# A change to a kernel

A Trainium2 kernel in Tile for eight cores. Each change is traced through the code before it is run; then its result is given, and at the end why.

## The inputs

From the reference program:

~~~python
D_MODEL = 1024
BATCH = 1
SEQ = 256
DEPTH = 2
CONV_DIM = 512
CONV_WIDTH = 31
SB_HEADS = 8
SB_HEAD_DIM = 64
SB_DIM = SB_HEADS * SB_HEAD_DIM
SB_BLOCK = 128
GLA_HEADS = 4
GLA_DK = 128
GLA_DV = 128
GLA_KDIM = GLA_HEADS * GLA_DK
GLA_VDIM = GLA_HEADS * GLA_DV
GLA_GATE_RANK = 16
GLA_GATE_TAU = 16.0
GLA_CHUNK = 64
N_BRANCH = 3
IN_SIZES = (2 * CONV_DIM, 3 * SB_DIM, GLA_KDIM, GLA_KDIM, GLA_VDIM, GLA_VDIM, GLA_GATE_RANK, N_BRANCH * D_MODEL)
IN_COLS = 2 * CONV_DIM + 3 * SB_DIM + 2 * GLA_KDIM + 2 * GLA_VDIM + GLA_GATE_RANK + N_BRANCH * D_MODEL
D_FF = 2816
N_EXPERTS = 8
TOP_K = 2
D_FF_EXPERT = 3584
N_ADA = 6
EPS = 1e-6
kernel_name = 'hybrid_gated_conv_stickbreak_gla_moe'
_drawn_inputs = setup_float32
def setup_float32(seed: int = 0) -> dict:
    key = jax.random.key(0)
    ks = iter(jax.random.split(key, 40))
    def nrm(shape, scale):
        return jax.random.normal(next(ks), shape, jnp.float32) * scale
    def gain(shape):
        return 1.0 + nrm(shape, 0.02)
    L = DEPTH
    ND = (DEPTH + 1) // 2
    NM = DEPTH // 2
    return {
        'x': nrm((BATCH, SEQ, D_MODEL), 1.0),
        'c': nrm((BATCH, D_MODEL), 1.0),
        'ada_w': nrm((L, D_MODEL, N_ADA * D_MODEL), 0.5 * D_MODEL ** -0.5),
        'ada_b': nrm((L, N_ADA * D_MODEL), 0.02),
        'mix_pre_g': gain((L, D_MODEL)),
        'mix_post_g': gain((L, D_MODEL)),
        'ffn_pre_g': gain((L, D_MODEL)),
        'ffn_post_g': gain((L, D_MODEL)),
        'w_in': nrm((L, D_MODEL, IN_COLS), D_MODEL ** -0.5),
        'gla_a2': nrm((L, GLA_GATE_RANK, GLA_KDIM), GLA_GATE_RANK ** -0.5),
        'gla_a_b': nrm((L, GLA_KDIM), 0.02),
        'conv_dw': nrm((L, CONV_WIDTH, CONV_DIM), CONV_WIDTH ** -0.5),
        'conv_dw_b': nrm((L, CONV_DIM), 0.02),
        'conv_ln_g': gain((L, CONV_DIM)),
        'conv_ln_b': nrm((L, CONV_DIM), 0.02),
        'gla_norm_g': gain((L, GLA_VDIM)),
        'w_conv_out': nrm((L, CONV_DIM, D_MODEL), CONV_DIM ** -0.5),
        'w_sb_out': nrm((L, SB_DIM, D_MODEL), SB_DIM ** -0.5),
        'w_gla_out': nrm((L, GLA_VDIM, D_MODEL), GLA_VDIM ** -0.5),
        'w_o': nrm((L, D_MODEL, D_MODEL), D_MODEL ** -0.5),
        'ffn_w_gate': nrm((ND, D_MODEL, D_FF), D_MODEL ** -0.5),
        'ffn_w_up': nrm((ND, D_MODEL, D_FF), D_MODEL ** -0.5),
        'ffn_w_down': nrm((ND, D_FF, D_MODEL), D_FF ** -0.5),
        'router_w': nrm((NM, D_MODEL, N_EXPERTS), D_MODEL ** -0.5),
        'moe_w_gate': nrm((NM, N_EXPERTS, D_MODEL, D_FF_EXPERT), D_MODEL ** -0.5),
        'moe_w_up': nrm((NM, N_EXPERTS, D_MODEL, D_FF_EXPERT), D_MODEL ** -0.5),
        'moe_w_down': nrm((NM, N_EXPERTS, D_FF_EXPERT, D_MODEL), D_FF_EXPERT ** -0.5),
    }
def setup_float32(seed=0):
    import zlib
    import numpy as np
    out = dict(_drawn_inputs(seed))
    spreads = {}
    factors = {'mix_post_g': 2.83,
     'ffn_post_g': 4.062,
     'gla_a_b': 8.0,
     'conv_dw_b': 4.358,
     'conv_ln_g': 3.386,
     'gla_norm_g': 8.0}
    for name, (base, spread) in spreads.items():
        noise = np.random.default_rng([zlib.crc32(name.encode()), seed]).standard_normal(out[name].shape)
        drawn = base * np.exp(spread * noise) if base else spread * noise
        out[name] = __import__('jax').numpy.asarray(drawn.astype(out[name].dtype))
    for name, factor in factors.items():
        out[name] = (out[name] * factor).astype(out[name].dtype)
    return out
def setup_inputs():
    return {k: jnp.asarray(v).astype(jnp.bfloat16) for k, v in setup_float32(0).items()}
~~~

## The kernel

This version passes the check below. Parts that the changes do not touch are left out, as marked.

~~~python
from concourse import mybir
import concourse.bass as bass
F32 = mybir.dt.float32
BF = mybir.dt.bfloat16
H16 = mybir.dt.float16
AF = mybir.ActivationFunctionType
OP = mybir.AluOpType
AXL = mybir.AxisListType
AX = ("core_a", "core_b", "hbm")
HD = ("core_a", "core_b")
G8 = [list(range(8))]
EPS = 1e-6
def input_shard_spec():
    return {
        "ada_w": (None, None, AX),
        "ada_b": (None, AX),
        "gla_a2": (None, None, HD),
        "gla_a_b": (None, HD),
        "conv_dw": (None, None, AX),
        "conv_dw_b": (None, AX),
        "conv_ln_g": (None, AX),
        "conv_ln_b": (None, AX),
# ... lines 23 to 33 left out
    }
def bc_mid(ap, n):
    p, f = ap.shape
    return ap.unsqueeze(1).broadcast_to([p, n, f])
def bc_last(ap, n):
    p, f = ap.shape
    return ap.unsqueeze(2).broadcast_to([p, f, n])
def kernel(tc, ins, outs):
    nc = tc.nc
    V, A, P, PE = nc.vector, nc.scalar, nc.gpsimd, nc.tensor
# ... lines 44 to 46 left out
    cst = cst_cm.__enter__()
    wk_cm = tc.sbuf_pool(name="wk", bufs=1)
    wk = wk_cm.__enter__()
# ... lines 50 to 52 left out
    wp = wp_cm.__enter__()
    def ps(name, dt=F32, w=512):
        return psp.tile([128, w], dt, name=name, tag="bank")
    def dyn(w, base, width, stride):
        return w[:, bass.ds(pid * stride + base, width)].rearrange("(k p) f -> p k f", p=128)
    phase = [None, []]
    dep = mybir.DependencyInfo(mybir.DependencyClass.NoSync, mybir.DependencyReason.DATA)
    def ACT(o, i, f, **kw):
        r = A.activation(o, i, f, **kw)
        if f in (AF.Exp, AF.Ln, AF.Tanh) and phase[0] is not None:
            tc.add_manual_dep(r.ins, phase[0].ins.name, dep, reason="table phase")
            phase[1].append(r)
        return r
    def set_phase(nm):
        p = A.preload_act_table_set(nm)
        for r in phase[1]:
            tc.add_manual_dep(p.ins, r.ins.name, dep, reason="table phase")
        phase[0], phase[1] = p, []
    def sigmoid(o, x):
        V.tensor_scalar_max(o, x, -80.0)
        ACT(o, o, AF.Exp, scale=-1.0)
        ACT(o, o, AF.Ln, bias=1.0)
        ACT(o, o, AF.Exp, scale=-1.0)
    def sig_mul(o, e, x):
        V.tensor_scalar_add(e, e, 1.0)
        V.reciprocal(e, e)
        V.tensor_tensor(o, x, e, OP.mult)
    def rsqrt(o, i, eps, scale=1.0):
        ACT(o, i, AF.Ln, bias=eps, scale=scale)
        ACT(o, o, AF.Exp, scale=-0.5)
    set_phase("natural_log_exp_and_others")
    zer = cst.tile([8, 512], H16, name="zer")
    V.memset(zer[:], 0.0)
    epst = cst.tile([128, 3], F32, name="epst")
    for i, v in enumerate((EPS, 1024 * EPS, 128 * EPS)):
        V.memset(epst[:, i:i + 1], v)
    onesf = cst.tile([128, 128], F32, name="onesf")
    V.memset(onesf[:], 1.0)
    negones = cst.tile([128, 128], F32, name="negones")
    V.memset(negones[:], -1.0)
    idf = cst.tile([128, 128], F32, name="idf")
    P.affine_select(out=idf[:], in_=onesf[:], pattern=[[-1, 128]], compare_op=OP.is_equal, fill=0.0, base=0, channel_multiplier=1)
    idb = cst.tile([128, 128], BF, name="idb")
    V.tensor_copy(idb[:], idf[:])
    idh = cst.tile([128, 128], H16, name="idh")
    V.tensor_copy(idh[:], idf[:])
    msk = cst.tile([128, 128], F32, name="msk")
    P.affine_select(out=msk[:], in_=onesf[:], pattern=[[1, 128]], compare_op=OP.is_gt, fill=0.0, base=0, channel_multiplier=-1)
    mneg = cst.tile([128, 128], BF, name="mneg")
    V.tensor_scalar(mneg[:], msk[:], 30000.0, -30000.0, OP.mult, OP.add)
    nu = cst.tile([128, 128], F32, name="nu")
    P.affine_select(out=nu[:], in_=negones[:], pattern=[[-1, 128]], compare_op=OP.is_ge, fill=0.0, base=0, channel_multiplier=1)
    nuh = cst.tile([128, 128], H16, name="nuh")
    V.tensor_copy(nuh[:], nu[:])
    noh = cst.tile([128, 128], H16, name="noh")
    V.memset(noh[:], -1.0)
    mg = cst.tile([128, 128], F32, name="mg")
    P.affine_select(out=mg[:], in_=onesf[:], pattern=[[1, 128]], compare_op=OP.is_ge, fill=0.0, base=0, channel_multiplier=-1)
    P.memset(mg[0:64, 64:128], 0.0)
    smk = cst.tile([128, 256], F32, name="smk")
    V.memset(smk[:], 1.0)
    V.memset(smk[:].rearrange("p (n c) -> p n c", n=4)[:, :, 0:1], 0.0)
    sel = cst.tile([128, 2], F32, name="sel")
# ... lines 116 to 118 left out
    sel8 = cst.tile([128, 8, 2], F32, name="sel8")
# ... lines 120 to 122 left out
    selt = cst.tile([16, 128], F32, name="selt")
    V.tensor_copy(selt[:], pst[0:16, 0:128])
    ioi = cst.tile([128, 129], mybir.dt.int32, name="ioi")
    P.iota(ioi[:, 0:128], pattern=[[1, 128]], base=1, channel_multiplier=0)
    P.iota(ioi[:, 128:129], pattern=[[0, 1]], base=1, channel_multiplier=1)
    iof = cst.tile([128, 2, 128], H16, name="iof")
    V.tensor_copy(iof[:, 0, :], ioi[:, 0:128])
    V.tensor_scalar_add(iof[:, 1, :], iof[:, 0, :], 128.0)
    iop = cst.tile([128, 2], F32, name="iop")
    V.tensor_copy(iop[:, 0:1], ioi[:, 128:129])
    V.tensor_scalar_add(iop[:, 1:2], iop[:, 0:1], 128.0)
    selE = cst.tile([8, 8, 128], H16, name="selE")
    V.tensor_copy(selE[:], bc_last(idf[0:8, 0:8], 128))
    rowsA = cst.tile([20, 128], BF, name="rowsA")
    nc.sync.dma_start(out=rowsA[0:8, :], in_=ins["c"].rearrange("o (k p) -> (o k) p", p=128))
    nc.scalar.dma_start(out=rowsA[8:20, :], in_=ins["ada_b"].rearrange("l (k p) -> (l k) p", p=128))
    xt = wk.tile([128, 2, 1024], BF, name="xt", tag="pt")
    for j in range(2):
        nc.sync.dma_start(out=xt[:, j, :], in_=ins["x"][0, 128 * j:128 * j + 128, :])
    rows = cst.tile([64, 128], BF, name="rows")
    for i, n in enumerate(["mix_pre_g", "mix_post_g", "ffn_pre_g", "ffn_post_g"]):
        P.dma_start(out=rows[16 * i:16 * i + 16, :], in_=ins[n].rearrange("l (k p) -> (l k) p", p=128))
    rows2 = cst.tile([72, 128], BF, name="rows2")
    P.dma_start(out=rows2[0:62, 0:64], in_=ins["conv_dw"].rearrange("l j c -> (l j) c"))
    for i, n in enumerate(["conv_dw_b", "conv_ln_g", "conv_ln_b", "gla_norm_g"]):
        P.dma_start(out=rows2[62 + 2 * i:64 + 2 * i, 0:64], in_=ins[n][:, :])
    rows3 = cst.tile([2, 128], BF, name="rows3")
    P.dma_start(out=rows3[:], in_=ins["gla_a_b"][:, :])
    a2b = cst.tile([16, 2, 128], BF, name="a2b")
    P.dma_start(out=a2b[:], in_=ins["gla_a2"].rearrange("l r c -> r l c"))
    xo = wk.tile([32, 1024], BF, name="xo", tag="pr")
    nc.scalar.dma_start(out=xo[:], in_=ins["x"][0][bass.ds(pid * 32, 32), :])
    rwb = cst.tile([128, 8, 8], BF, name="rwb")
    adaw = [None, None]
    flight, depth = [], [6]
    sync_dep = mybir.DependencyInfo(mybir.DependencyClass.Sync, mybir.DependencyReason.DATA)
    def LD(out, in_):
        r = nc.sync.dma_start(out=out, in_=in_)
        if phase[0] is not None:
            if len(flight) >= depth[0]:
                tc.add_manual_dep(r.ins, flight[-depth[0]].ins.name, sync_dep, reason="few loads in flight")
            flight.append(r)
        return r
    NB = 12416
    def block():
        return wp.tile([128, NB], BF, name="blk", tag="blk", bufs=4)
    def part(b, o, *dims):
        n = 1
        for q in dims:
            n *= q
        v = b[:, o:o + n]
        if len(dims) == 2:
            return v.rearrange("p (a f) -> p a f", a=dims[0])
        return v.rearrange("p (a c f) -> p a c f", a=dims[0], c=dims[1])
    ablk = block()
    def load_ada(l):
        adaw[l] = part(ablk, 6144 * l, 8, 768)
        src = ins["ada_w"][l].rearrange("(k p) f -> p k f", p=128)
        for h in range(2):
            LD(adaw[l][:, 4 * h:4 * h + 4, :], src[:, 4 * h:4 * h + 4, :])
    W = [dict(), dict()]
    def load_mixer(l):
        w = ins["w_in"][l]
        d = W[l]
        hd = pid // 2
        d["b"] = block()
        d["n"] = 0
        def mk(nm, shape):
            n = 1
            for q in shape[1:]:
                n *= q
            d["n"] += n
            return part(d["b"], d["n"] - n, *shape[1:])
        d["mk"] = mk
        d["ag"] = mk("wag", [128, 8, 128])
        LD(d["ag"][:, :, 0:64], dyn(w, 0, 64, 64))
        LD(d["ag"][:, :, 64:128], dyn(w, 512, 64, 64))
        d["lr"] = mk("wlr", [128, 8, 80])
        LD(d["lr"][:, :, 0:64], dyn(w, 4096, 64, 64))
        LD(d["lr"][:, :, 64:80], w[:, 4608:4624].rearrange("(k p) f -> p k f", p=128))
        d["gk"] = mk("wgk", [128, 8, 128])
        LD(d["gk"][:], w[:, bass.ds(hd * 128 + 3072, 128)].rearrange("(k p) f -> p k f", p=128))
        d["gq"] = mk("wgq", [128, 8, 128])
        LD(d["gq"][:], w[:, bass.ds(hd * 128 + 2560, 128)].rearrange("(k p) f -> p k f", p=128))
        d["qk"] = mk("wqk", [128, 8, 128])
        LD(d["qk"][:, :, 0:64], dyn(w, 1024, 64, 64))
        LD(d["qk"][:, :, 64:128], dyn(w, 1536, 64, 64))
        d["v"] = mk("wv", [128, 8, 192])
        LD(d["v"][:, :, 0:64], dyn(w, 2048, 64, 64))
        LD(d["v"][:, :, 64:128], dyn(w, 3584, 64, 64))
        oth = hd * 256 + 64 - pid * 64
        oth = nc.s_assert_within(oth, 0, 448) if False else oth
        LD(d["v"][:, :, 128:192], w[:, bass.ds(nc.snap(oth + 3584, min_val=3584, max_val=4032), 64)].rearrange("(k p) f -> p k f", p=128))
        d["gt"] = mk("wgt", [128, 8, 3, 128])
        for c in range(3):
            LD(d["gt"][:, :, c, :], dyn(w, 4624 + 1024 * c, 128, 128))
    def load_outs(l):
        d = W[l]
        d["co"] = d["mk"]("wco", [128, 8, 128])
        src = ins["w_conv_out"][l].rearrange("(r c) f -> c r f", c=64)
        LD(d["co"][0:64], src)
        LD(d["co"][64:128], src)
        d["sg"] = d["mk"]("wsg", [128, 8, 128])
        LD(d["sg"][0:64], ins["w_sb_out"][l].rearrange("(r c) f -> c r f", c=64))
        LD(d["sg"][64:128], ins["w_gla_out"][l].rearrange("(r c) f -> c r f", c=64))
        d["o"] = d["mk"]("wo", [128, 8, 128])
        LD(d["o"][:], ins["w_o"][l].rearrange("(k p) f -> p k f", p=128))
    def load_ffn():
        d = W[0]
        fb = block()
        for n in ("gate", "up"):
            d[n] = part(fb, 2816 * (n == "up"), 8, 352)
            LD(d[n][:], ins["ffn_w_" + n][0].rearrange("(k p) f -> p k f", p=128))
        d["down"] = part(fb, 5632, 3, 1024)
        wd = ins["ffn_w_down"][0]
        LD(d["down"][:, 0:2, :], wd[0:256].rearrange("(k p) f -> p k f", p=128))
        LD(d["down"][0:96, 2, :], wd[256:352])
    MOE = []
    def load_moe(e):
        b = block()
        gu = part(b, 0, 8, 896)
        dn = part(b, 7168, 4, 1024)
        sg = ins["moe_w_gate"][0, e].rearrange("(k p) f -> p k f", p=128)
        su = ins["moe_w_up"][0, e].rearrange("(k p) f -> p k f", p=128)
        for h in range(2):
            ks = slice(4 * h, 4 * h + 4)
            LD(gu[:, ks, 0:448], sg[:, ks, :])
            LD(gu[:, ks, 448:512], su[:, ks, 384:448])
            LD(gu[:, ks, 512:896], su[:, ks, 0:384])
        wd = ins["moe_w_down"][0, e]
        LD(dn[:, 0:3, :], wd[0:384].rearrange("(k p) f -> p k f", p=128))
        LD(dn[0:64, 3, :], wd[384:448])
        return gu, dn
    load_ada(0)
    load_mixer(0)
    depth[0] = 2
    load_outs(0)
    load_ada(1)
    load_ffn()
    nc.sync.dma_start(out=rwb[:], in_=ins["router_w"][0].rearrange("(k p) e -> p k e", p=128))
    load_mixer(1)
    load_outs(1)
    for e in range(8):
        if e == 4:
            depth[0] = 6
        MOE.append(load_moe(e))
    vec = cst.tile([128, 84], F32, name="vec")
    prt = ps("rowsA_ps", BF, 128)
    PE.transpose(prt[:, 0:20], rowsA[:], idb[0:20, 0:20])
    V.tensor_copy(vec[:, 64:84], prt[:, 0:20])
    cT = vec[:, 64:72]
    ce = cst.tile([128, 8], F32, name="ce")
    ACT(ce[:], cT, AF.Exp, scale=-1.0)
    cond = cst.tile([128, 8], F32, name="cond")
    sig_mul(cond[:], ce[:], cT)
    chl = cst.tile([128, 8, 2], H16, name="chl")
# ... lines 279 to 282 left out
    V.tensor_copy(vec[:, 0:64], prt1[:, 0:64])
    def gather(ev, mine, pattern, kind="repeat"):
        with tc.collective(replica_groups=G8, shared_outs=[ev], sems=1) as cc:
            (r,) = cc.sems
            inc = cc.remote_dma_broadcast_einops(ev, mine, remote_sem=r, **{kind: pattern})
            cc.wait_inc(r, inc, acquire=[ev])
    a2f = cst.tile([16, 2, 128], F32, name="a2f")
    def late_vectors():
        def after(r):
            tc.add_manual_dep(r.ins, ADA0[0].ins.name, dep, reason="behind the first ada")
# ... lines 293 to 297 left out
        vec2 = cst.tile([128, 72], F32, name="vec2")
        V.tensor_copy(vec2[:], prt2[:, 0:72])
        nvec2 = cst.tile([128, 72], F32, name="nvec2")
        V.tensor_scalar_mul(nvec2[:], vec2[:], -1.0)
        gng = cst.tile([128, 2], F32, name="gng")
# ... lines 303 to 305 left out
    MOD = [None, None]
    def ada(l):
# ... lines 308 to 311 left out
        m0 = wk.tile([128, 6], F32, name=f"m0_{l}")
        V.reduce_sum(m0[:], pm[:, 0:12].rearrange("p (j t) -> p j t", t=2), axis=AXL.X)
        ADA0.append(V.tensor_add(m0[:], m0[:], vec[:, 72 + 6 * l:78 + 6 * l]))
        mod = cst.tile([128, 8, 6], F32, name=f"mod{l}")
# ... lines 316 to 321 left out
        for nm, sc, gi in (("am", 8, 0), ("af", 32, 2)):
            t = cst.tile([128, 8], F32, name=f"{nm}{l}")
            V.scalar_tensor_tensor(t[:], m[:, sc:sc + 8], 1.0, g(gi), OP.add, OP.mult)
            d[nm] = t[:]
            t2 = cst.tile([128, 8], F32, name=f"{nm}x{l}")
            V.tensor_scalar_mul(t2[:], t[:], 32.0)
            d[nm + "32"] = t2[:]
        for nm, sc, gi in (("gm", 16, 1), ("gf", 40, 3)):
            t = cst.tile([128, 8], F32, name=f"{nm}{l}")
# ... lines 331 to 333 left out
    ss = wk.tile([128, 2], F32, name="ss")
    xn = wk.tile([128, 2, 1024], F32, name="xn", tag="big")
    for j in range(2):
        ACT(xn[:, j, :], xt[:, j, :], AF.Square, accum_out=ss[:, j:j + 1])
    rs0 = wk.tile([128, 2], F32, name="rs0")
# ... lines 339 to 341 left out
    X = cst.tile([128, 8, 32], F32, name="X")
# ... lines 343 to 347 left out
    hT = wk.tile([128, 8, 8, 32], H16, name="hT", tag="hT", bufs=2)
# ... lines 349 to 354 left out
        pv = px[:, c0:c0 + 256].rearrange("p (r t) -> p r t", r=8)
# ... lines 356 to 360 left out
    def sub_norm(y, gp, a32, sh, l, nm, last=False):
        v = wk.tile([128, 4, 8, 32], F32, name="nv", tag="big")
        sr = wk.tile([128, 4, 32], F32, name="sr", tag="sr")
        def total(a, b):
            pn = ps(f"pn{a}_{nm}")
            V.reduce_sum(sr[:, a:b], v[:, a:b].rearrange("p i k t -> p i t k"), axis=AXL.X)
            PE.matmul(pn[:, 0:32 * (b - a)], lhsT=onesf[:], rhs=sr[:, a:b].rearrange("p i t -> p (i t)"), start=True, stop=True)
            return pn
        if not last:
            P.tensor_tensor(v[:, 3], X[:], X[:], OP.mult)
            pX = total(3, 4)
            sX = wk.tile([128, 32], F32, name="sX", tag="sX")
            A.copy(sX[:], pX[:, 0:32])
        ACT(v[:, 0], y, AF.Square)
        yg = wk.tile([128, 8, 32], F32, name="yg", tag="t1", bufs=2)
        V.tensor_tensor(yg[:], y, bc_last(gp, 32), OP.mult)
        pn = total(0, 1)
        if not last:
            ACT(v[:, 1], yg[:], AF.Square)
            V.scalar_tensor_tensor(v[:, 2], X[:], 2.0, yg[:], OP.mult, OP.mult)
            pn2 = total(1, 3)
        rs = wk.tile([128, 32], F32, name="rs", tag="rs", bufs=2)
        rsqrt(rs[:], pn[:, 0:32], epst[:, 1:2])
        if last:
            V.tensor_tensor(yg[:], yg[:], bc_mid(rs[:], 8), OP.mult)
            V.tensor_add(X[:], X[:], yg[:])
            return None
        s2 = wk.tile([128, 32], F32, name="s2", tag="rs2", bufs=2)
        s3 = wk.tile([128, 32], F32, name="s3", tag="rs3", bufs=2)
        V.tensor_tensor(s2[:], pn2[:, 0:32], rs[:], OP.mult)
        V.tensor_tensor(s2[:], s2[:], pn2[:, 32:64], OP.add)
        V.tensor_tensor(s2[:], s2[:], rs[:], OP.mult)
        V.tensor_tensor(s2[:], s2[:], sX[:], OP.add)
        V.tensor_scalar_max(s3[:], s2[:], 0.0)
        rs2 = wk.tile([128, 32], F32, name="rs2", tag="rs", bufs=2)
        rsqrt(rs2[:], s3[:], epst[:, 1:2])
        V.tensor_tensor(yg[:], yg[:], bc_mid(rs[:], 8), OP.mult)
        V.tensor_add(X[:], X[:], yg[:])
        xa = wk.tile([128, 8, 32], F32, name="xa", tag="t1", bufs=2)
        V.tensor_tensor(xa[:], X[:], bc_last(a32, 32), OP.mult)
        V.tensor_tensor(xa[:], xa[:], bc_mid(rs2[:], 8), OP.mult)
        h32 = wk.tile([128, 8, 32], F32, name="h32", tag="h32")
        ho = wk.tile([128, 256], H16, name="ho", tag="ho", bufs=2)
        V.tensor_tensor(ho[:].rearrange("p (k t) -> p k t", k=8), xa[:], bc_last(sh, 32), OP.add)
        if nm == "m1":
            V.tensor_tensor(h32[:], xa[:], bc_last(sh, 32), OP.add)
        return h32, ho
    def gather_h(hp):
        ho = hp[1]
        hh = wk.tile([128, 8, 8, 32], H16, name="hT", tag="hT", bufs=2)
        gather(hh[:].rearrange("p r k t -> p r (k t)"), ho[:], "R p f -> S p R f")
        return hh
    def mixer(l, hT):
        d = W[l]
        def proj(name, wt, M):
            pt = ps(name)
            pv = pt[0:M, 0:256].rearrange("p (r t) -> p r t", r=8)
            for k in range(8):
                PE.matmul(pv, lhsT=wt[:, k, :], rhs=hT[:, :, k, :], start=(k == 0), stop=(k == 7))
            return pt
        def wt(nm, shape, dt=F32, bufs=1):
            n = 1
            for q in shape[1:]:
                n *= q
            sh = {"hc": "pt", "me": "pr"}.get(nm)
            if sh:
                return wk.tile(shape, dt, name=nm, tag=sh)
            if dt == F32 and n <= 256:
                return wk.tile(shape, dt, name=nm, tag="t1k", bufs=14)
            return wk.tile(shape, dt, name=nm, tag=nm, bufs=bufs)
        plr = proj(f"plr{l}", d["lr"], 80)
        glr = wt("glr", [16, 256])
        A.copy(glr[:], plr[64:80, 0:256])
        pag = proj(f"pag{l}", d["ag"], 128)
        eg = wt("eg", [64, 256])
# ... lines 436 to 441 left out
        Y = wt("Y", [128, 158], H16)
# ... lines 443 to 511 left out
        pz = ps(f"pz{l}")
        def zz(dst, stop):
            PE.matmul(dst[:, 0:256], lhsT=kT[:, 0:128], rhs=qT[:], start=True, stop=stop)
        zz(pz, True)
# ... lines 516 to 539 left out
        S = []
# ... lines 541 to 582 left out
        ev = wk.tile([128, 8, 384], H16, name="ev", tag="ev")
        gather(ev[:], pay[:], "R p f -> S p R f")
        set_phase("exp_and_others")
        eg3 = wt("eg3", [128, 3, 256])
        for c in range(3):
            pg = ps(f"pg{l}{c}")
            pv = pg[:, 0:256].rearrange("p (r t) -> p r t", r=8)
            for k in range(8):
                PE.matmul(pv, lhsT=d["gt"][:, k, c, :], rhs=hT[:, :, k, :], start=(k == 0), stop=(k == 7))
            ACT(eg3[:, c, :], pg[:, 0:256], AF.Tanh, scale=0.5)
        set_phase("natural_log_exp_and_others")
        pyb, pyg, pc0, pc1 = ps(f"pyb{l}"), ps(f"pyg{l}"), ps(f"pc0{l}"), ps(f"pc1{l}")
        for r in range(8):
            fl = dict(start=(r == 0), stop=(r == 7))
            PE.matmul(pyb[:, 0:256], lhsT=d["sg"][0:64, r, :], rhs=ev[0:64, r, 0:256], **fl)
            PE.matmul(pyg[:, 0:256], lhsT=d["sg"][64:128, r, :], rhs=ev[64:128, r, 0:256], **fl)
        for r in range(8):
            fl = dict(start=(r == 0), stop=(r == 7))
            PE.matmul(pc0[:, 0:128], lhsT=d["co"][0:64, r, :], rhs=ev[0:64, r, 256:384], **fl)
            PE.matmul(pc1[:, 0:128], lhsT=d["co"][64:128, r, :], rhs=ev[64:128, r, 256:384], **fl)
        mb = wt("mb", [128, 256])
        V.scalar_tensor_tensor(mb[:], eg3[:, 1, :], 1.0, pyb[:, 0:256], OP.add, OP.mult)
        mc = wt("mc", [128, 256])
        V.scalar_tensor_tensor(mc[:], eg3[:, 2, :], 1.0, pyg[:, 0:256], OP.add, OP.mult)
        V.tensor_add(mb[:], mb[:], mc[:])
        ma = wt("ma", [128, 256])
        V.scalar_tensor_tensor(ma[:, 0:128], eg3[:, 0, 0:128], 1.0, pc0[:, 0:128], OP.add, OP.mult)
        V.scalar_tensor_tensor(ma[:, 128:256], eg3[:, 0, 128:256], 1.0, pc1[:, 0:128], OP.add, OP.mult)
        m16 = wt("m16", [128, 256], H16)
        V.tensor_add(m16[:], mb[:], ma[:])
        me = wt("me", [128, 8, 256], H16)
        gather(me[:], m16[:], "R p f -> S p R f")
        py = ps(f"py{l}")
# ... lines 616 to 622 left out
    def evac(pt, banks):
        for k in range(8):
            src = banks[k // 2][:, 256 * (k % 2):256 * (k % 2) + 256].rearrange("p (s t) -> p s t", s=8)
            if k % 2:
                V.tensor_scalar_mul(pt[:, :, k, :], src, 0.5)
            else:
                A.mul(pt[:, :, k, :], src, 0.5)
    def exchange(pt, nm):
        pr = wk.tile([128, 8, 256], H16, name="pr", tag="pr", bufs=1)
        gather(pr[:], pt[:].rearrange("p s k t -> p s (k t)"), "R p S f -> S p R f", kind="rearrange")
        acc = ps(f"acc_{nm}")
        for r in range(8):
            PE.matmul(acc[:, 0:256], lhsT=idh[:], rhs=pr[:, r, :], start=(r == 0), stop=(r == 7))
        return acc[:, 0:256].rearrange("p (k t) -> p k t", k=8)
    def ffn(hT):
        d = W[0]
        set_phase("exp_and_others")
        act = wk.tile([128, 3, 256], H16, name="act", tag="hs", bufs=2)
        for i, M in enumerate((128, 128, 96)):
            pg, pu = ps(f"fg{i}"), ps(f"fu{i}")
            for pt, wn in ((pg, "gate"), (pu, "up")):
                pv = pt[0:M, 0:256].rearrange("p (r t) -> p r t", r=8)
                for k in range(8):
                    PE.matmul(pv, lhsT=d[wn][:, k, 128 * i:128 * i + M], rhs=hT[:, :, k, :], start=(k == 0), stop=(k == 7))
            e = wk.tile([128, 256], F32, name="fe", tag="th", bufs=2)
            ACT(e[0:M], pg[0:M, 0:256], AF.Tanh, scale=0.5)
            V.scalar_tensor_tensor(e[0:M], e[0:M], 1.0, pg[0:M, 0:256], OP.add, OP.mult)
            V.tensor_tensor(act[0:M, i, :], e[0:M], pu[0:M, 0:256], OP.mult)
# ... lines 651 to 655 left out
        pt = wk.tile([128, 8, 8, 32], H16, name="pt", tag="pt", bufs=1)
# ... lines 657 to 659 left out
    def route(h32, ho):
        hv = ho[:].rearrange("p (k t) -> p k t", k=8)
        hl = wk.tile([128, 8, 32], H16, name="hl")
        V.tensor_tensor(hl[:], h32[:], hv, OP.subtract)
        pl = ps("pl")
        for k in range(8):
            PE.matmul(pl[0:32, 0:8], lhsT=hv[:, k, :], rhs=rwb[:, k, :], start=(k == 0), stop=False)
        for k in range(8):
            PE.matmul(pl[0:32, 0:8], lhsT=hl[:, k, :], rhs=rwb[:, k, :], start=False, stop=(k == 7))
        lg = wk.tile([32, 8], F32, name="lg")
        V.tensor_copy(lg[:], pl[0:32, 0:8])
        mx = wk.tile([32, 8], F32, name="mx")
        V.max(mx[:], lg[:])
        ex = wk.tile([32, 9], F32, name="ex")
        nm1 = wk.tile([32, 1], F32, name="nm1")
        V.tensor_scalar_mul(nm1[:], mx[:, 0:1], -1.0)
        ACT(ex[:, 0:8], lg[:], AF.Exp, bias=nm1[:])
        ACT(ex[:, 8:9], mx[:, 1:2], AF.Exp, bias=nm1[:])
        V.tensor_scalar_add(ex[:, 8:9], ex[:, 8:9], 1.0)
        V.reciprocal(ex[:, 8:9], ex[:, 8:9])
        cmb = wk.tile([32, 8], F32, name="cmb")
        V.tensor_scalar(cmb[:], lg[:], mx[:, 1:2], ex[:, 8:9], OP.is_ge, OP.mult)
        V.tensor_tensor(cmb[:], cmb[:], ex[:, 0:8], OP.mult)
        pct = ps("pct")
        PE.transpose(pct[0:8, 0:32], cmb[:], idf[0:32, 0:32])
        ct = wk.tile([8, 32], F32, name="ct")
        V.tensor_copy(ct[:], pct[0:8, 0:32])
        call = wk.tile([8, 8, 32], F32, name="call")
        gather(call[:], ct[:], "R p f -> S p R f")
        return call
    def token_rows(ho):
        hr = wk.tile([32, 1024], H16, name="hr", tag="fo")
        pr_ = ps("hr_ps", H16, 1024)
        for k in range(8):
            PE.transpose(pr_[0:32, 128 * k:128 * k + 128], ho[:, 32 * k:32 * k + 32], idh[:])
        A.copy(hr[:, 0:512], pr_[0:32, 0:512])
        V.tensor_copy(hr[:, 512:1024], pr_[0:32, 512:1024])
        htok = wk.tile([128, 2, 1024], H16, name="htok", tag="hT", bufs=2)
        with tc.collective(replica_groups=G8, shared_outs=[htok[:]], sems=1) as cc:
            (r,) = cc.sems
            inc = 0
            for j in range(2):
                inc += cc.remote_dma_broadcast_einops(htok[:, j, :], hr[16 * j:16 * j + 16, :], remote_sem=r, repeat="R p f -> S (R p) f")
            cc.wait_inc(r, inc, acquire=[htok[:]])
        return htok
    def moe(h32, ho):
        htok = token_rows(ho)
        call = route(h32, ho)
        set_phase("exp_and_others")
        callf = call[:].rearrange("e r t -> e (r t)")
        mk_ = wk.tile([8, 256], F32, name="mk_")
        V.tensor_single_scalar(mk_[:], callf, 0.0, op=OP.is_gt)
        cum = wk.tile([8, 256], F32, name="cum")
        V.tensor_tensor_scan(cum[:], onesf[0:8, 0:1].broadcast_to([8, 256]), mk_[:], 0.0, OP.mult, OP.add)
        posp = wk.tile([8, 2, 8, 16], F32, name="posp")
        cv = cum[:].rearrange("e (r j q) -> e j r q", r=8, j=2)
# ... lines 716 to 721 left out
        posT = wk.tile([128, 16], F32, name="posT")
        V.tensor_copy(posT[:], pt_[:, 0:16])
        pc16 = wk.tile([8, 512], H16, name="pc16")
        P.tensor_tensor(pc16[:, 0:256], cum[:], mk_[:], OP.mult)
        P.tensor_copy(pc16[:, 256:512], callf)
        ov = wk.tile([8, 1], F32, name="ov")
# ... lines 728 to 731 left out
        ovi = wk.tile([1, 9], mybir.dt.int32, name="ovi")
        V.tensor_copy(ovi[:, 8:9], pov[0:1, 0:1])
        V.tensor_scalar(ovi[:, 0:8], pov[0:1, 8:16], 1.0, 128.0, OP.max, OP.min)
        G = wk.tile([128, 2, 8, 128], BF, name="G", tag="ev")
        Sc = wk.tile([128, 8, 256], H16, name="Sc", tag="hT", bufs=2)
        ys = wk.tile([128, 8, 1024], H16, name="ys", tag="big")
        shp = [None] * 8
        def mm(out, lhsT, rhs, e, dyn_, **kw):
            if not dyn_:
                return PE.matmul(out, lhsT=lhsT, rhs=rhs, **kw)
            reg, mv = shp[e]
            r = PE.matmul(out.shape_from_register(reg), lhsT=lhsT, rhs=rhs.shape_from_register(reg), **kw)
            tc.add_manual_dep(r.ins, mv.ins.name, dep, reason="token count of the expert")
            return r
        def make_G(e, b):
            for j in range(2):
                V.tensor_scalar(G[:, j, e, :], iof[:, b, :], posT[:, 8 * j + e:8 * j + e + 1], None, OP.is_equal)
        def make_S(e, b, pb):
            PE.matmul(pb[:, 0:512], lhsT=selE[:, e, :], rhs=pc16[:], start=True, stop=True)
            sb_ = wk.tile([128, 512], H16, name="sb_", tag="sb_")
            A.copy(sb_[:], pb[:, 0:512])
            V.scalar_tensor_tensor(Sc[:, e, :], sb_[:, 0:256], iop[:, b:b + 1], sb_[:, 256:512], OP.is_equal, OP.mult)
        def pick(e, phs, dyn_):
            hs = wk.tile([128, 8, 128], BF, name="hs", tag="hs", bufs=2)
            for h in range(2):
                ph = phs[h]
                for k in range(4):
                    for j in range(2):
                        c0 = 512 * h + 128 * k
                        mm(ph[:, 128 * k:128 * k + 128], htok[:, j, c0:c0 + 128], G[:, j, e, :], e, dyn_, start=(j == 0), stop=(j == 1))
                dst = hs[:, 4 * h:4 * h + 4, :].rearrange("p k s -> p (k s)")
                if h:
                    V.tensor_copy(dst, ph[:])
                else:
                    A.copy(dst, ph[:])
            return hs
        def gate_up(e, gu, hs, pg, pu, dyn_):
            for c in range(7):
                dst = pg[:, 128 * c:128 * c + 128] if c < 4 else pu[:, 128 * c - 512:128 * c - 384]
                for k in range(8):
                    mm(dst, gu[:, k, 128 * c:128 * c + 128], hs[:, k, :], e, dyn_, start=(k == 0), stop=(k == 7))
            th = wk.tile([128, 512], F32, name="th", tag="th", bufs=2)
            ACT(th[:], pg[:], AF.Tanh, scale=0.5)
            V.scalar_tensor_tensor(th[:], th[:], 1.0, pg[:], OP.add, OP.mult)
            act = wk.tile([128, 4, 128], H16, name="mact", tag="mact", bufs=2)
            V.tensor_tensor(act[:, 0:3, :].rearrange("p i s -> p (i s)"), th[:, 0:384], pu[:, 0:384], OP.mult)
            V.tensor_tensor(act[0:64, 3, :], th[0:64, 384:512], pg[64:128, 384:512], OP.mult)
            return act
        def down(e, dn, act, pys):
            for h in range(2):
                py = pys[h]
                for i in range(4):
                    M = 128 if i < 3 else 64
                    PE.matmul(py[:], lhsT=act[0:M, i, :], rhs=dn[0:M, i, 512 * h:512 * h + 512], start=(i == 0), stop=(i == 3))
                dst = ys[:, e, 512 * h:512 * h + 512]
                if h:
                    V.tensor_copy(dst, py[:])
                else:
                    A.copy(dst, py[:])
        def scatter():
            banks = [ps(f"md{b}") for b in range(4)]
            for m in range(8):
                dst = banks[m // 2][:, 256 * (m % 2):256 * (m % 2) + 256]
                for e in range(8):
                    PE.matmul(dst, lhsT=ys[:, e, 128 * m:128 * m + 128], rhs=Sc[:, e, :], start=(e == 0), stop=(e == 7))
            return banks
        pgs = [ps(f"mpg{i}") for i in range(2)]
        pus = [ps(f"mpu{i}") for i in range(2)]
        phs = [ps(f"mph{i}") for i in range(2)]
        pys = [ps(f"mpy{i}") for i in range(2)]
        for t in phs + pgs + pus:
            PE.matmul(t[:], lhsT=zer[:, 0:128], rhs=zer[:], start=True, stop=True)
        make_G(0, 0)
        hs = pick(0, phs, False)
        _, cnt = nc.values_load_multi_w_load_instructions(ovi[:, 0:8], engines=[mybir.EngineType.PE], min_val=1, max_val=128)
        for e in range(8):
            reg = PE.shape_register(e)
            shp[e] = (reg, PE.move_shape([reg], [[(1, cnt[e])]]))
        prev = None
        for e in range(8):
            act = gate_up(e, MOE[e][0], hs, pgs[e % 2], pus[e % 2], True)
            if e < 7:
                make_G(e + 1, 0)
                hs = pick(e + 1, phs, True)
            if e == 0:
                for q in range(8):
                    make_S(q, 0, pys[q % 2])
            if prev is not None:
                down(e - 1, MOE[e - 1][1], prev, pys)
            prev = act
        down(7, MOE[7][1], prev, pys)
        pt = wk.tile([128, 8, 8, 32], H16, name="pt", tag="pt", bufs=1)
        evac(pt, scatter())
        over = nc.values_load(ovi[:, 8:9], min_val=0, max_val=256)
        ph = phase[0]
        phase[0] = None
        with tc.If(over > 0):
            for e in range(8):
                w = load_moe(e)
# ... lines 831 to 836 left out
            for k in range(8):
                src = banks[k // 2][:, 256 * (k % 2):256 * (k % 2) + 256].rearrange("p (s t) -> p s t", s=8)
                V.scalar_tensor_tensor(pt[:, :, k, :], src, 0.5, pt[:, :, k, :], OP.mult, OP.add)
        phase[0] = ph
        set_phase("natural_log_exp_and_others")
        return exchange(pt, "moe")
    DG = []
    def build_dg(l):
        dg = cst.tile([128, 31, 128], BF, name="dg", tag="dg")
        for j in range(0, 31, 4):
            n = min(4, 31 - j)
            P.tensor_tensor(dg[:, j:j + n, :], bc_mid(idf[:], n), bc_last(vec2[:, 31 * l + j:31 * l + j + n], 128), OP.mult)
        DG.append(dg)
# ... lines 850 to 860 left out
    acc = moe(*h32)
    sub_norm(acc, MOD[1]["gf"], None, None, 1, "f1", last=True)
    fo = wk.tile([32, 1024], BF, name="fo", tag="fo")
    for q in range(2):
        pf = ps(f"pf{q}")
        for k in range(4):
            PE.transpose(pf[0:32, 128 * k:128 * k + 128], X[:, 4 * q + k, :], idf[:])
        V.tensor_copy(fo[:, 512 * q:512 * q + 512], pf[0:32, :])
    fe = wk.tile([32, 8, 1024], BF, name="fe_", tag="big")
    gather(fe[:], fo[:], "R p f -> S p R f")
    nc.sync.dma_start(out=out[0].rearrange("(r t) f -> t r f", r=8), in_=fe[:])
# ... lines 872 to 874 left out
~~~

## The check

Each version is built for the chip and then run in the instruction-level simulator with its race detector on. The run must end, and the outputs must be finite and agree with the reference within bounds. A version can fail by a data race, a semaphore race, a deadlock, NaN or inf, wrong values, a read of memory that it has not written, or a refusal by the build. The simulator fills memory that was never written with NaN and refuses most reads of bytes that still belong to an earlier tile. Tile gives a tile its slot at its first write; tiles of one tag take their slots in the order in which the code first writes them, while other ready work may be reordered; a deadlock over slots is found when the kernel is built.

## Change 1, to the kernel above

~~~diff
--- before.py
+++ after.py
@@ -153,19 +153,23 @@
     xo = wk.tile([32, 1024], BF, name="xo", tag="pr")
     nc.scalar.dma_start(out=xo[:], in_=ins["x"][0][bass.ds(pid * 32, 32), :])
     rwb = cst.tile([128, 8, 8], BF, name="rwb")
+    P.dma_start(out=rwb[:], in_=ins["router_w"][0].rearrange("(k p) e -> p k e", p=128))
     adaw = [None, None]
-    flight, depth = [], [6]
+    flight, depth, gate, lastmm = [], [5], [None], [None]
     sync_dep = mybir.DependencyInfo(mybir.DependencyClass.Sync, mybir.DependencyReason.DATA)
     def LD(out, in_):
         r = nc.sync.dma_start(out=out, in_=in_)
+        if gate[0] is not None:
+            tc.add_manual_dep(r.ins, gate[0].ins.name, sync_dep, reason="load window")
         if phase[0] is not None:
             if len(flight) >= depth[0]:
                 tc.add_manual_dep(r.ins, flight[-depth[0]].ins.name, sync_dep, reason="few loads in flight")
             flight.append(r)
         return r
-    NB = 12416
-    def block():
-        return wp.tile([128, NB], BF, name="blk", tag="blk", bufs=4)
+    def block(kind):
+        if kind == "a":
+            return wp.tile([128, 7168], BF, name="blka", tag="blka", bufs=5)
+        return wp.tile([128, 5120], BF, name="blkb", tag="blkb", bufs=4)
     def part(b, o, *dims):
         n = 1
         for q in dims:
@@ -174,9 +178,8 @@
         if len(dims) == 2:
             return v.rearrange("p (a f) -> p a f", a=dims[0])
         return v.rearrange("p (a c f) -> p a c f", a=dims[0], c=dims[1])
-    ablk = block()
     def load_ada(l):
-        adaw[l] = part(ablk, 6144 * l, 8, 768)
+        adaw[l] = part(block("a"), 0, 8, 768)
         src = ins["ada_w"][l].rearrange("(k p) f -> p k f", p=128)
         for h in range(2):
             LD(adaw[l][:, 4 * h:4 * h + 4, :], src[:, 4 * h:4 * h + 4, :])
@@ -185,14 +188,17 @@
         w = ins["w_in"][l]
         d = W[l]
         hd = pid // 2
-        d["b"] = block()
-        d["n"] = 0
+        d["a"], d["b"] = block("a"), block("b")
+        d["na"] = d["nb"] = 0
         def mk(nm, shape):
+            if nm == "wlr":
+                return wp.tile(shape, BF, name=nm, tag=nm, bufs=1)
             n = 1
             for q in shape[1:]:
                 n *= q
-            d["n"] += n
-            return part(d["b"], d["n"] - n, *shape[1:])
+            w = "b" if nm in ("wgt", "wco", "wsg") else "a"
+            d["n" + w] += n
+            return part(d[w], d["n" + w] - n, *shape[1:])
         d["mk"] = mk
         d["ag"] = mk("wag", [128, 8, 128])
         LD(d["ag"][:, :, 0:64], dyn(w, 0, 64, 64))
@@ -229,19 +235,17 @@
         LD(d["o"][:], ins["w_o"][l].rearrange("(k p) f -> p k f", p=128))
     def load_ffn():
         d = W[0]
-        fb = block()
+        fa, fb = block("a"), block("b")
         for n in ("gate", "up"):
-            d[n] = part(fb, 2816 * (n == "up"), 8, 352)
+            d[n] = part(fa, 2816 * (n == "up"), 8, 352)
             LD(d[n][:], ins["ffn_w_" + n][0].rearrange("(k p) f -> p k f", p=128))
-        d["down"] = part(fb, 5632, 3, 1024)
+        d["down"] = part(fb, 0, 3, 1024)
         wd = ins["ffn_w_down"][0]
         LD(d["down"][:, 0:2, :], wd[0:256].rearrange("(k p) f -> p k f", p=128))
         LD(d["down"][0:96, 2, :], wd[256:352])
     MOE = []
-    def load_moe(e):
-        b = block()
-        gu = part(b, 0, 8, 896)
-        dn = part(b, 7168, 4, 1024)
+    def load_gu(e):
+        gu = part(block("a"), 0, 8, 896)
         sg = ins["moe_w_gate"][0, e].rearrange("(k p) f -> p k f", p=128)
         su = ins["moe_w_up"][0, e].rearrange("(k p) f -> p k f", p=128)
         for h in range(2):
@@ -249,23 +253,18 @@
             LD(gu[:, ks, 0:448], sg[:, ks, :])
             LD(gu[:, ks, 448:512], su[:, ks, 384:448])
             LD(gu[:, ks, 512:896], su[:, ks, 0:384])
+        GU[e] = gu
+    def load_dn(e):
+        dn = part(block("b"), 0, 4, 1024)
         wd = ins["moe_w_down"][0, e]
-        LD(dn[:, 0:3, :], wd[0:384].rearrange("(k p) f -> p k f", p=128))
+        LD(dn[:, 0:2, :], wd[0:256].rearrange("(k p) f -> p k f", p=128))
+        LD(dn[:, 2:3, :], wd[256:384].rearrange("(k p) f -> p k f", p=128))
         LD(dn[0:64, 3, :], wd[384:448])
-        return gu, dn
+        DN[e] = dn
+    GU, DN = [None] * 8, [None] * 8
     load_ada(0)
     load_mixer(0)
-    depth[0] = 2
     load_outs(0)
-    load_ada(1)
-    load_ffn()
-    nc.sync.dma_start(out=rwb[:], in_=ins["router_w"][0].rearrange("(k p) e -> p k e", p=128))
-    load_mixer(1)
-    load_outs(1)
-    for e in range(8):
-        if e == 4:
-            depth[0] = 6
-        MOE.append(load_moe(e))
     vec = cst.tile([128, 84], F32, name="vec")
     prt = ps("rowsA_ps", BF, 128)
     PE.transpose(prt[:, 0:20], rowsA[:], idb[0:20, 0:20])
@@ -394,8 +393,8 @@
         V.tensor_scalar_max(s3[:], s2[:], 0.0)
         rs2 = wk.tile([128, 32], F32, name="rs2", tag="rs", bufs=2)
         rsqrt(rs2[:], s3[:], epst[:, 1:2])
-        V.tensor_tensor(yg[:], yg[:], bc_mid(rs[:], 8), OP.mult)
-        V.tensor_add(X[:], X[:], yg[:])
+        P.tensor_tensor(yg[:], yg[:], bc_mid(rs[:], 8), OP.mult)
+        P.tensor_tensor(X[:], X[:], yg[:], OP.add)
         xa = wk.tile([128, 8, 32], F32, name="xa", tag="t1", bufs=2)
         V.tensor_tensor(xa[:], X[:], bc_last(a32, 32), OP.mult)
         V.tensor_tensor(xa[:], xa[:], bc_mid(rs2[:], 8), OP.mult)
@@ -416,7 +415,7 @@
             pt = ps(name)
             pv = pt[0:M, 0:256].rearrange("p (r t) -> p r t", r=8)
             for k in range(8):
-                PE.matmul(pv, lhsT=wt[:, k, :], rhs=hT[:, :, k, :], start=(k == 0), stop=(k == 7))
+                lastmm[0] = PE.matmul(pv, lhsT=wt[:, k, :], rhs=hT[:, :, k, :], start=(k == 0), stop=(k == 7))
             return pt
         def wt(nm, shape, dt=F32, bufs=1):
             n = 1
@@ -429,6 +428,18 @@
                 return wk.tile(shape, dt, name=nm, tag="t1k", bufs=14)
             return wk.tile(shape, dt, name=nm, tag=nm, bufs=bufs)
         plr = proj(f"plr{l}", d["lr"], 80)
+        gate[0] = lastmm[0]
+        if l == 0:
+            load_ada(1)
+            load_ffn()
+            load_mixer(1)
+            load_outs(1)
+        else:
+            load_gu(2)
+            load_dn(0)
+            load_gu(3)
+            load_dn(1)
+            load_dn(2)
         glr = wt("glr", [16, 256])
         A.copy(glr[:], plr[64:80, 0:256])
         pag = proj(f"pag{l}", d["ag"], 128)
@@ -583,13 +594,13 @@
         ev = wk.tile([128, 8, 384], H16, name="ev", tag="ev")
         gather(ev[:], pay[:], "R p f -> S p R f")
         set_phase("exp_and_others")
-        eg3 = wt("eg3", [128, 3, 256])
+        eg3 = [wt(f"eg{c}", [128, 256]) for c in range(3)]
         for c in range(3):
             pg = ps(f"pg{l}{c}")
             pv = pg[:, 0:256].rearrange("p (r t) -> p r t", r=8)
             for k in range(8):
                 PE.matmul(pv, lhsT=d["gt"][:, k, c, :], rhs=hT[:, :, k, :], start=(k == 0), stop=(k == 7))
-            ACT(eg3[:, c, :], pg[:, 0:256], AF.Tanh, scale=0.5)
+            ACT(eg3[c][:], pg[:, 0:256], AF.Tanh, scale=0.5)
         set_phase("natural_log_exp_and_others")
         pyb, pyg, pc0, pc1 = ps(f"pyb{l}"), ps(f"pyg{l}"), ps(f"pc0{l}"), ps(f"pc1{l}")
         for r in range(8):
@@ -601,13 +612,13 @@
             PE.matmul(pc0[:, 0:128], lhsT=d["co"][0:64, r, :], rhs=ev[0:64, r, 256:384], **fl)
             PE.matmul(pc1[:, 0:128], lhsT=d["co"][64:128, r, :], rhs=ev[64:128, r, 256:384], **fl)
         mb = wt("mb", [128, 256])
-        V.scalar_tensor_tensor(mb[:], eg3[:, 1, :], 1.0, pyb[:, 0:256], OP.add, OP.mult)
+        V.scalar_tensor_tensor(mb[:], eg3[1][:], 1.0, pyb[:, 0:256], OP.add, OP.mult)
         mc = wt("mc", [128, 256])
-        V.scalar_tensor_tensor(mc[:], eg3[:, 2, :], 1.0, pyg[:, 0:256], OP.add, OP.mult)
+        V.scalar_tensor_tensor(mc[:], eg3[2][:], 1.0, pyg[:, 0:256], OP.add, OP.mult)
         V.tensor_add(mb[:], mb[:], mc[:])
         ma = wt("ma", [128, 256])
-        V.scalar_tensor_tensor(ma[:, 0:128], eg3[:, 0, 0:128], 1.0, pc0[:, 0:128], OP.add, OP.mult)
-        V.scalar_tensor_tensor(ma[:, 128:256], eg3[:, 0, 128:256], 1.0, pc1[:, 0:128], OP.add, OP.mult)
+        V.scalar_tensor_tensor(ma[:, 0:128], eg3[0][:, 0:128], 1.0, pc0[:, 0:128], OP.add, OP.mult)
+        V.scalar_tensor_tensor(ma[:, 128:256], eg3[0][:, 128:256], 1.0, pc1[:, 0:128], OP.add, OP.mult)
         m16 = wt("m16", [128, 256], H16)
         V.tensor_add(m16[:], mb[:], ma[:])
         me = wt("me", [128, 8, 256], H16)
@@ -643,7 +654,11 @@
             for pt, wn in ((pg, "gate"), (pu, "up")):
                 pv = pt[0:M, 0:256].rearrange("p (r t) -> p r t", r=8)
                 for k in range(8):
-                    PE.matmul(pv, lhsT=d[wn][:, k, 128 * i:128 * i + M], rhs=hT[:, :, k, :], start=(k == 0), stop=(k == 7))
+                    lastmm[0] = PE.matmul(pv, lhsT=d[wn][:, k, 128 * i:128 * i + M], rhs=hT[:, :, k, :], start=(k == 0), stop=(k == 7))
+            if i == 0:
+                gate[0] = lastmm[0]
+                load_gu(0)
+                load_gu(1)
             e = wk.tile([128, 256], F32, name="fe", tag="th", bufs=2)
             ACT(e[0:M], pg[0:M, 0:256], AF.Tanh, scale=0.5)
             V.scalar_tensor_tensor(e[0:M], e[0:M], 1.0, pg[0:M, 0:256], OP.add, OP.mult)
@@ -688,7 +703,7 @@
         gather(call[:], ct[:], "R p f -> S p R f")
         return call
     def token_rows(ho):
-        hr = wk.tile([32, 1024], H16, name="hr", tag="fo")
+        hr = wk.tile([32, 1024], H16, name="hr", tag="th", bufs=2)
         pr_ = ps("hr_ps", H16, 1024)
         for k in range(8):
             PE.transpose(pr_[0:32, 128 * k:128 * k + 128], ho[:, 32 * k:32 * k + 32], idh[:])
@@ -708,7 +723,10 @@
         set_phase("exp_and_others")
         callf = call[:].rearrange("e r t -> e (r t)")
         mk_ = wk.tile([8, 256], F32, name="mk_")
-        V.tensor_single_scalar(mk_[:], callf, 0.0, op=OP.is_gt)
+        gate[0] = V.tensor_single_scalar(mk_[:], callf, 0.0, op=OP.is_gt)
+        depth[0] = 6
+        load_gu(4)
+        load_dn(3)
         cum = wk.tile([8, 256], F32, name="cum")
         V.tensor_tensor_scan(cum[:], onesf[0:8, 0:1].broadcast_to([8, 256]), mk_[:], 0.0, OP.mult, OP.add)
         posp = wk.tile([8, 2, 8, 16], F32, name="posp")
@@ -734,7 +752,9 @@
         V.tensor_scalar(ovi[:, 0:8], pov[0:1, 8:16], 1.0, 128.0, OP.max, OP.min)
         G = wk.tile([128, 2, 8, 128], BF, name="G", tag="ev")
         Sc = wk.tile([128, 8, 256], H16, name="Sc", tag="hT", bufs=2)
-        ys = wk.tile([128, 8, 1024], H16, name="ys", tag="big")
+        yl = cst.tile([128, 4, 1024], H16, name="yl", tag="dg")
+        yh = wk.tile([128, 4, 1024], H16, name="yh", tag="big")
+        ys = [(yl if e < 4 else yh)[:, e % 4, :] for e in range(8)]
         shp = [None] * 8
         def mm(out, lhsT, rhs, e, dyn_, **kw):
             if not dyn_:
@@ -748,7 +768,7 @@
                 V.tensor_scalar(G[:, j, e, :], iof[:, b, :], posT[:, 8 * j + e:8 * j + e + 1], None, OP.is_equal)
         def make_S(e, b, pb):
             PE.matmul(pb[:, 0:512], lhsT=selE[:, e, :], rhs=pc16[:], start=True, stop=True)
-            sb_ = wk.tile([128, 512], H16, name="sb_", tag="sb_")
+            sb_ = wk.tile([128, 512], H16, name="sb_", tag="mact", bufs=2)
             A.copy(sb_[:], pb[:, 0:512])
             V.scalar_tensor_tensor(Sc[:, e, :], sb_[:, 0:256], iop[:, b:b + 1], sb_[:, 256:512], OP.is_equal, OP.mult)
         def pick(e, phs, dyn_):
@@ -778,12 +798,12 @@
             V.tensor_tensor(act[0:64, 3, :], th[0:64, 384:512], pg[64:128, 384:512], OP.mult)
             return act
         def down(e, dn, act, pys):
-            for h in range(2):
+            for h in (1, 0):
                 py = pys[h]
                 for i in range(4):
                     M = 128 if i < 3 else 64
                     PE.matmul(py[:], lhsT=act[0:M, i, :], rhs=dn[0:M, i, 512 * h:512 * h + 512], start=(i == 0), stop=(i == 3))
-                dst = ys[:, e, 512 * h:512 * h + 512]
+                dst = ys[e][:, 512 * h:512 * h + 512]
                 if h:
                     V.tensor_copy(dst, py[:])
                 else:
@@ -793,41 +813,51 @@
             for m in range(8):
                 dst = banks[m // 2][:, 256 * (m % 2):256 * (m % 2) + 256]
                 for e in range(8):
-                    PE.matmul(dst, lhsT=ys[:, e, 128 * m:128 * m + 128], rhs=Sc[:, e, :], start=(e == 0), stop=(e == 7))
+                    PE.matmul(dst, lhsT=ys[e][:, 128 * m:128 * m + 128], rhs=Sc[:, e, :], start=(e == 0), stop=(e == 7))
             return banks
         pgs = [ps(f"mpg{i}") for i in range(2)]
         pus = [ps(f"mpu{i}") for i in range(2)]
         phs = [ps(f"mph{i}") for i in range(2)]
         pys = [ps(f"mpy{i}") for i in range(2)]
-        for t in phs + pgs + pus:
-            PE.matmul(t[:], lhsT=zer[:, 0:128], rhs=zer[:], start=True, stop=True)
+        def zero(*ts):
+            for t in ts:
+                PE.matmul(t[:], lhsT=zer[:, 0:128], rhs=zer[:], start=True, stop=True)
         make_G(0, 0)
         hs = pick(0, phs, False)
+        zero(pgs[0], pus[0])
         _, cnt = nc.values_load_multi_w_load_instructions(ovi[:, 0:8], engines=[mybir.EngineType.PE], min_val=1, max_val=128)
         for e in range(8):
             reg = PE.shape_register(e)
             shp[e] = (reg, PE.move_shape([reg], [[(1, cnt[e])]]))
         prev = None
         for e in range(8):
-            act = gate_up(e, MOE[e][0], hs, pgs[e % 2], pus[e % 2], True)
+            act = gate_up(e, GU[e], hs, pgs[e % 2], pus[e % 2], True)
+            if e < 3:
+                load_gu(e + 5)
+            if e == 0:
+                zero(pgs[1], pus[1])
+            make_S(e, 0, pys[0])
             if e < 7:
                 make_G(e + 1, 0)
                 hs = pick(e + 1, phs, True)
-            if e == 0:
-                for q in range(8):
-                    make_S(q, 0, pys[q % 2])
             if prev is not None:
-                down(e - 1, MOE[e - 1][1], prev, pys)
+                down(e - 1, DN[e - 1], prev, pys)
+                if e + 3 < 8:
+                    load_dn(e + 3)
             prev = act
-        down(7, MOE[7][1], prev, pys)
+        down(7, DN[7], prev, pys)
         pt = wk.tile([128, 8, 8, 32], H16, name="pt", tag="pt", bufs=1)
         evac(pt, scatter())
         over = nc.values_load(ovi[:, 8:9], min_val=0, max_val=256)
+        set_phase("natural_log_exp_and_others")
         ph = phase[0]
-        phase[0] = None
+        phase[0] = gate[0] = None
         with tc.If(over > 0):
+            A.preload_act_table_set("exp_and_others")
             for e in range(8):
-                w = load_moe(e)
+                load_gu(e)
+                load_dn(e)
+                w = GU[e], DN[e]
                 make_G(e, 1)
                 hs = pick(e, [ps("oh0"), ps("oh1")], False)
                 act = gate_up(e, w[0], hs, ps("og"), ps("ou"), False)
@@ -837,8 +867,8 @@
             for k in range(8):
                 src = banks[k // 2][:, 256 * (k % 2):256 * (k % 2) + 256].rearrange("p (s t) -> p s t", s=8)
                 V.scalar_tensor_tensor(pt[:, :, k, :], src, 0.5, pt[:, :, k, :], OP.mult, OP.add)
+            A.preload_act_table_set("natural_log_exp_and_others")
         phase[0] = ph
-        set_phase("natural_log_exp_and_others")
         return exchange(pt, "moe")
     DG = []
     def build_dg(l):
@@ -860,14 +890,21 @@
     h32 = sub_norm(y[:], MOD[1]["gm"], MOD[1]["af32"], MOD[1]["shf"], 1, "m1")
     acc = moe(*h32)
     sub_norm(acc, MOD[1]["gf"], None, None, 1, "f1", last=True)
-    fo = wk.tile([32, 1024], BF, name="fo", tag="fo")
+    fo = wk.tile([32, 1024], BF, name="fo", tag="th", bufs=2)
     for q in range(2):
         pf = ps(f"pf{q}")
         for k in range(4):
             PE.transpose(pf[0:32, 128 * k:128 * k + 128], X[:, 4 * q + k, :], idf[:])
         V.tensor_copy(fo[:, 512 * q:512 * q + 512], pf[0:32, :])
-    fe = wk.tile([32, 8, 1024], BF, name="fe_", tag="big")
-    gather(fe[:], fo[:], "R p f -> S p R f")
-    nc.sync.dma_start(out=out[0].rearrange("(r t) f -> t r f", r=8), in_=fe[:])
+    fe = wk.tile([128, 2, 1024], BF, name="fe_", tag="big")
+    with tc.collective(replica_groups=G8, shared_outs=[fe[:]], sems=1) as cc:
+        (r,) = cc.sems
+        inc = 0
+        for j in range(2):
+            inc += cc.remote_dma_broadcast_einops(fe[:, j, :], fo[16 * j:16 * j + 16, :], remote_sem=r, repeat="R p f -> S (R p) f")
+        cc.wait_inc(r, inc, acquire=[fe[:]])
+    ov_ = out[0].rearrange("(r j q) f -> j r q f", r=8, j=2)
+    nc.sync.dma_start(out=ov_[0], in_=fe[:, 0, :])
+    nc.scalar.dma_start(out=ov_[1], in_=fe[:, 1, :])
     for cm in (wp_cm, ps_cm, wk_cm, cst_cm):
         cm.__exit__(None, None, None)
~~~

### Trace

1. Hunks in order.
- `rwb` moves from the sync queue to an early `P.dma_start`.
- `LD` gains a sync dependency on `gate[0]`; window `depth` becomes 5.
- Tag `blk` (4 × 12416) splits into `blka` (5 × 7168) and `blkb` (4 × 5120); `wlr` gets its own tag with bufs=1.
- `load_moe` splits into `load_gu` and `load_dn`, with lists `GU` and `DN`. Most loads move into mixer, ffn and moe.
- `sub_norm`: two V ops on `yg` and `X` become P ops.
- `eg3` becomes three tiles of tag `t1k`.
- `hr` and `fo` move to tag `th`.
- `ys` becomes `yl` (cst, tag `dg`) and `yh` (tag `big`).
- `sb_` moves to tag `mact`, bufs=2.
- `down` runs h as (1, 0). Zeroing is split. `make_S(e)` runs in every trip, always on `pys[0]`.
- The table loads around the `If` move. `fe` becomes [128, 2, 1024], with two output DMAs.

2. Do the pieces fit the blocks? Mixer "a": wag, wgk, wgq and wqk at 1024 each, wv 1536, wo 1024, which is 6656 of 7168. Mixer "b": wgt 3072, wco 1024, wsg 1024, exactly 5120. Ada needs 6144. Ffn gate/up needs 5632, down 3072. Expert gate/up needs 7168, down 4096. Every slice is inside its block.

3. Space. `wp` goes from 4 × 24832 = 99328 bytes to 5 × 14336 + 4 × 10240 + 1280 = 113920, up 14592. Falling away: the `fo` tag 2048, `eg3` 3072, `sb_` 1024, and `big` from 16384 to 8192 by the printed tiles (`xn` and `yh` need 8192). `dg` grows from 7936 to 8192. The net is about 512 bytes; the full total cannot be formed because some tiles are not printed. Nothing here points to a refusal.

4. Can the `blka` slots block? First writes: ada0, mixer0, ada1, ffn, mixer1 fill five. gu0 needs ada0 released, and it is requested in ffn, after layer 0's mixer. gu1 needs mixer0, whose last reader is the `wo` product. gu2, in mixer 1, needs ada1; `MOD[1]` must exist by layer 1's mixer, although the calling lines are left out. gu3 needs ffn. gu4, in moe, needs mixer1. gu5, gu6 and gu7 are requested after `gate_up` of e = 0, 1, 2, which are the last readers of gu0, gu1, gu2. All releases precede the requests.

5. `blkb`: mixer0, ffn, mixer1, dn0 fill four. dn1 takes mixer0's slot, dn2 ffn's, dn3 mixer1's. `load_dn(e + 3)` at e=1 follows `down(0)`, so dn4 takes dn0's slot. At e=4 dn7 follows `down(3)`. Each `DN[e - 1]` and `GU[e]` is assigned before its use. `wlr` of layer 1 waits for the layer 0 `plr` matmuls, which also form its gate. No cycle in the load tags.

6. P ops in `sub_norm`: `yg`, `rs` and `X` are all SBUF. The Trainium skill (PSUM page) forbids GPSIMD any PSUM operand; none is one here. Reads of `X` by V follow through tracked dependencies.

7. `t1k`: eg0 to eg2 come after the `ev` gather, then mb, mc, ma. At most six of these can be live together out of 14. Earlier users are partly left out, but the printed tail adds no wait on a later release.

8. `th`: `hr` is 2048 bytes per partition, as is `th`. `hr` is last read by the broadcast, before experts begin; two slots suffice. `fo` comes after all experts. `yl` follows both `dg` tiles, whose convolution use is over by moe.

9. Tag `mact` now carries `mact` ("name="mact", tag="mact", bufs=2") and `sb_` ("tag="mact", bufs=2"), both 1024 bytes. Does the rotation keep a slot free for `sb_`? Trip e=0: `gate_up(0)` writes act0 into slot 0. `make_S(0, 0, pys[0])` writes sb0 into slot 1; its only reader is the following `scalar_tensor_tensor` into `Sc`, so slot 1 is released. `prev` is None, so no `down` runs, and act0 stays live.

10. Trip e=1: `act = gate_up(1, ...)` first writes act1, which takes slot 1, because act0 is still unread. Then `make_S(1, 0, pys[0])`: the PE matmul writes `pys[0]`, and `A.copy(sb_[:], pb[:, 0:512])` is the first write of sb1. Both slots are held: slot 0 by act0, whose readers are in `down(0)`, and slot 1 by act1, whose readers are in `down(1)` of trip 2. The question is whether `down(0)` can be issued ahead of that copy, since other ready work may be reordered.

11. `down(0, DN[0], prev, pys)` runs `for h in (1, 0)`. For h=1 it accumulates act0 into `pys[1]`, which `make_S` does not touch, so these four matmuls can go ahead. For h=0 it writes `py = pys[0]`, with `lhsT=act[0:M, i, :]`. That bank still holds make_S(1)'s product until `A.copy` to sb1 has read it, so the write-after-read dependency puts the h=0 matmuls after the copy.

12. The loop is therefore: copy to sb1 → needs act0 released → needs `down(0)` h=0 matmuls → need the copy to sb1 to have read `pys[0]`. The other slot gives no exit: act1 is released only after `down(1)`, whose writes to `pys[0]` come after both make_S(1) and `down(0)`. Going ahead with h=1 frees only half of act0's readers. In the old code `sb_` had its own tag, so this wait did not exist. Any reordering keeps both edges, since one is a slot and the other a data hazard.

13. Remaining places. `yl`/`yh` indexing `e % 4` covers 8 experts of 1024 columns. The zeroing of `pgs[1]`, `pus[1]` comes in trip 0 before `gate_up(1)`; `phs` is written in full by `pick(0, phs, False)`. `fe`: token 32r + 16j + q lands at partition 16r + q, plane j, and the output view `(r j q)` matches. In the `If` the printed loads rotate through free slots; part of the rest of its body is left out.

14. Weighing: the only fault found is the cycle over tag `mact` at trip e=1. It uses only printed lines and holds on every schedule. It concerns slots, so it would be met at build time, before any numeric or race result. The forecast is a deadlock found while the kernel is built.

Verdict before the run: it deadlocks (chance of passing: 4 in 100).

### Result

The version deadlocked.

~~~text
concourse.bass_interp.DeadlockException: Deadlock detected!
Tile sb__1990 (needed by I-1991, InstTensorCopy from kernel.py::772) is waiting for a slot of tag 'mact' of pool 'wk' (bufs=2); all of that tag's slots are held by mact_1883, mact_1979.
Tile blkb_2024 (needed by I-2025, InstDMACopy from kernel.py::161) is waiting for a slot of tag 'blkb' (without tag= or offset=, a tile's tag is its name) of pool 'wp' (bufs=4); all of that tag's slots are held by blkb_1200, blkb_1211, blkb_1215, blkb_1667.
Tile hs_2406 (needed by I-2415, InstTensorCopy from kernel.py::786) is waiting for a slot of tag 'hs' (without tag= or offset=, a tile's tag is its name) of pool 'wk' (bufs=2); all of that tag's slots are held by hs_2204, hs_2305.
If the tiles on a line above must be live at the same time, raise bufs= for their tag or give some of them another tag.
Core 0, ins I-1992, InstTensorScalarPtr from kernel.py::773 deadlocked waiting for instruction I-1991, InstTensorCopy from kernel.py::772 to complete in instruction I-1992
Core 0, ins I-2019, InstMatmult from kernel.py::805 deadlocked waiting for instruction I-1991, InstTensorCopy from kernel.py::772 to complete in instruction I-2019
Core 0, ins I-2020, InstMatmult from kernel.py::805 deadlocked waiting for instruction I-2019, InstMatmult from kernel.py::805 to start in instruction I-2020
Core 0, ins I-2021, InstMatmult from kernel.py::805 deadlocked waiting for instruction I-2020, InstMatmult from kernel.py::805 to start in instruction I-2021
Core 0, ins I-2023, InstTensorCopy from kernel.py::810 deadlocked waiting for instruction I-2022, InstMatmult from kernel.py::805 to complete in instruction I-2023
Core 0, ins I-2088, InstTensorTensor from kernel.py::797 deadlocked waiting for instruction I-1991, InstTensorCopy from kernel.py::772 to start in instruction I-2088
[cut]
~~~

## Trying a fix

Steps 10 to 12 found it: sb__1990 is the copy target of I-1991 at line 772, while mact_1883 and mact_1979 are act0 and act1. I-2019 at line 805 waits for I-1991. The repair here is to let sb_ finish before the second act takes its slot.

~~~diff
--- before.py
+++ after.py
@@ -832,4 +832,5 @@
         prev = None
         for e in range(8):
+            make_S(e, 0, pys[0])
             act = gate_up(e, GU[e], hs, pgs[e % 2], pus[e % 2], True)
             if e < 3:
@@ -837,5 +838,4 @@
             if e == 0:
                 zero(pgs[1], pus[1])
-            make_S(e, 0, pys[0])
             if e < 7:
                 make_G(e + 1, 0)
~~~

In trip e, sb_ takes the slot freed by down(e - 2), releases it after the write into Sc, and the new act takes it; act(e - 1) holds only the other. The bank pys[0] is likewise free from down(e - 2), so no cycle remains, and no space is added. The blkb and hs waits should go with it. The risk is a second fault that the deadlock hid, for instance among the left-out lines of the If. Chance of passing: 82 in 100.

The patched version passed the check.

The pass confirms that writing `sb_` before `act` opens the cycle; the build found no other slot deadlock. It cures the fault and keeps the shared tag. In exchange, from trip 1 on, `act` takes its slot only once `sb_` has been read into `Sc`. "takes the slot freed by down(e - 2)" holds from e=2; in trip 1 it is the slot that act0 does not hold, and in trip 0 both slots are free. Whether the `If` body ran is not shown, and the patched version was not run on a chip.

## Why change 1 failed

The case turns on the rule stated with the check: a tile takes its slot at its first write, and tiles of one tag are first written in code order. The slot of an act comes back only after `down`, one trip later. Before the change `sb_` had its own tag, `sb_`, so it competed with no act, and the bank `pys[0]` alone could not close a cycle.

On a chip. The build stops while the instructions are being ordered, so no program exists and nothing reaches a chip.

The trace in hindsight. Steps 9 to 12 decided it and hold: the run reported step 12's loop. The recount gives 113920 bytes for `wp`, up 14592, and a net of 512; blocks of 6656 and 5120 also hold.

Step 5's `blkb` order holds by itself; blkb_2024 waited only because `down(0)` was stuck.

Steps 4, 7 and 13 rested partly on left-out lines (the `ada(1)` call, earlier `t1k` users, part of the `If` body). The patched version leaves all of these as they were and passed, which bears out the load and `t1k` slots and the output layout. It also answers step 3's open total: the build accepted the space, and the patch adds none. Whether the body of the `If` was executed in that run is not shown.

To carry over. When a scratch tile joins the tag of a software-pipelined tile, count the live holders at its first write in the second and later trips. If they fill the tag, check whether freeing any one of them always needs an instruction that waits on the scratch tile's own write, here through the shared bank `pys[0]`. If it does, moving the scratch tile's short life ahead of the pipelined tile's first write can be enough.
